# A change to a kernel

A Trainium2 kernel in raw Bass. Each change is traced through the code before it is run; then its result is given, and at the end why.

## The inputs

From the reference program:

~~~python
D_MODEL = 1024
BATCH = 1
SEQ = 256
DEPTH = 2
PLE_DIM = 256
ROPE_THETA = 10000.0
EPS = 1e-6
NEG_INF = -1e30
HEAD_DIM = 64
A_HEADS = 8
A_KV_GROUPS = 2
A_CMP_LEN = 32
A_CMP_STRIDE = 16
A_CMP_HIDDEN = 256
A_SEL_LEN = 64
A_TOPK = 16
A_WINDOW = 512
A_Q_CHUNK = 128
A_FORCE_BONUS = 1e4
B_HEADS = 8
B_KV_HEADS = 2
B_WINDOW = 128
B_BLOCK = 128
C_HEADS = 8
C_Q_RANK = 256
C_KV_RANK = 256
C_NOPE = 64
C_ROPE = 32
C_V = 64
C_Q_BLOCK = 128
D_FF = int(math.ceil(8 * D_MODEL / 3 / 256)) * 256
A_Q = A_HEADS * HEAD_DIM
A_KV = A_KV_GROUPS * HEAD_DIM
A_GATES = A_HEADS * 3
B_Q = B_HEADS * HEAD_DIM
B_KV = B_KV_HEADS * HEAD_DIM
IN_SIZES = (A_Q, A_KV, A_KV, A_KV, A_KV, A_KV, A_KV, A_GATES, B_Q, B_KV, B_KV, C_Q_RANK, C_KV_RANK, C_ROPE)
IN_COLS = sum(IN_SIZES)
A_OUT = A_HEADS * HEAD_DIM
B_OUT = B_HEADS * HEAD_DIM
C_OUT = C_HEADS * C_V
MEM_LEN = 256
CONV_WIDTH = 4
SSD_D_INNER = D_MODEL
SSD_HEAD_DIM = 64
SSD_HEADS = SSD_D_INNER // SSD_HEAD_DIM
SSD_GROUPS = 2
def setup_inputs(seed=0):
    out = dict(first_inputs(seed))
    for name, value in second_inputs(seed + 1).items():
        if name != "x":
            out[name + "_2"] = value
    return out
def setup_inputs(seed=0):
    import zlib
    import numpy as np
    out = dict(_drawn_inputs(seed))
    spreads = {}
    factors = {'a_cmp_pos_k': 5.27,
     'b_sinks': 5.005,
     'c_q_norm': 5.286,
     'c_kv_norm': 3.265,
     'ple_norm': 3.438,
     'norm_xattn_2': 8.0,
     'norm_mem_2': 8.0,
     'norm_ffn_2': 7.651,
     'norm_final_2': 8.698,
     'ssd_conv_b_2': 3.256,
     'ssd_norm_2': 4.419,
     'ml_conv_b_2': 4.407,
     'ml_i_bias_2': 64.0,
     'ml_norm_2': 7.428,
     'hgrn_lb_logits_2': 8.0,
     'hgrn_norm_2': 6.205}
    for name, (base, spread) in spreads.items():
        noise = np.random.default_rng([zlib.crc32(name.encode()), seed]).standard_normal(out[name].shape)
        drawn = base * np.exp(spread * noise) if base else spread * noise
        out[name] = __import__('jax').numpy.asarray(drawn.astype(out[name].dtype))
    for name, factor in factors.items():
        out[name] = (out[name] * factor).astype(out[name].dtype)
    return out
~~~

## The kernel

This version passes the check below. Parts that the changes do not touch are left out, as marked.

~~~python
from contextlib import ExitStack, contextmanager
import numpy as np
import concourse.bass as bass
from concourse import mybir
F32 = mybir.dt.float32
F32R = mybir.dt.float32r
I32 = mybir.dt.int32
U32 = mybir.dt.uint32
ALU = mybir.AluOpType
ACT = mybir.ActivationFunctionType
AX = mybir.AxisListType.X
P = 128
D = 1024
KT = D // P
T = 256
MT = T // P
DEPTH = 2
EPS = 1e-6
NEG = -1e30
HD = 64
BLK = 512
# ... lines 22 to 25 left out
N_CMP = (T - 32) // 16 + 1
# ... lines 27 to 29 left out
PE_HEADS, PE_KEYS, PE_TOP = 8, 128, 16
SLOTS_PER_TOKEN = PE_HEADS * PE_TOP
ROWS = 8
PER_GROUP = 2
# ... lines 34 to 39 stand in the diff
def columns(*sizes):
    at, out = 0, {}
    for name, n in sizes:
# ... lines 43 to 47 left out
P2, P2_W = columns(("norm_mix", KT), ("norm_xattn", KT), ("norm_mem", KT), ("norm_ffn", KT),
# ... lines 49 to 51 left out
                   ("lb_logits", DEPTH * KT), ("hgrn_norm", KT))
# ... lines 53 to 71 left out
        self.eng, self.sem, self.n = eng, sem, 0
# ... lines 73 to 87 left out
    def __init__(self, k, ph, start, without=0):
        self.k, self.ph = k, ph
        self.first, self.last = ph.first_chunk, k.next_chunk - without
# ... lines 91 to 143 left out
    def sem(self, what):
        if what not in self.sems:
            self.sems[what] = self.kern.nc.alloc_semaphore(name=f"{self.name}_{what}_{self.kern.n_phases}")
        return self.sems[what]
# ... lines 148 to 157 left out
class Kernel:
    def __init__(self, nc, dram, stack):
        self.nc, self.dram, self.stack = nc, dram, stack
        self.n_phases = self.n_parts = 0
        self.stream, self.stream_at, self.next_chunk = STREAM_1, 0, 0
        self.layer = None
# ... lines 164 to 170 left out
        self.x = sb("x", [P, MT, D])
        self.hT, hT_offset = sb_placed("hT", [P, KT, T])
        self.par = sb("par", [P, PAR_W])
        self.gain_row = sb("gain_row", [P, D])
# ... lines 175 to 184 left out
        self.stat = sb("stat", [P, 8, 64])
        self.unit = sb("unit", [P, 2])
        self.stage_index = sb("stage_index", [P, MT * SLOTS_PER_TOKEN], U32)
# ... lines 188 to 190 left out
        self.ps = stack.enter_context(nc.psum_tensor("ps", [P, 8, BLK], F32))
# ... lines 192 to 219 left out
    def phase(self, name):
        with ExitStack() as stack:
            ph = Phase(self, name, stack)
            yield ph
        self.n_phases += 1
    @contextmanager
    def engines(self, ph):
        nc = self.nc
        with nc.Block(no_gpsimd_drain=True) as block:
            yield block
        for s in ph.sems.values():
            nc.gpsimd.sem_clear(s)
        for s in self.cleared:
            nc.release_semaphore(s)
        self.cleared = list(ph.sems.values())
    def uses_before(self, v):
        s = v % SLOTS
        if self.layer is not None:
            return self.layer * USES_1[s] + v // SLOTS
        return (DEPTH * USES_1[s] if self.stream is STREAM_2 else 0) + v // SLOTS
# ... lines 240 to 242 left out
    def load_ahead(self, sp, ph, first=None, end=None):
        end = self.next_chunk if end is None else end
        for v in range(ph.first_chunk if first is None else first, end):
            a = v + SLOTS
            s = a % SLOTS
            if self.layer is not None:
                if a < CHUNKS_1:
                    source, uses = self.layer * CHUNKS_1 + a, self.uses_before(a)
                elif a >= VIRTUAL_1:
                    source, uses = (self.layer + 1) * CHUNKS_1 + (a - VIRTUAL_1), (self.layer + 1) * USES_1[s]
                else:
                    continue
            elif a < CHUNKS_2:
                source, uses = DEPTH * CHUNKS_1 + a, self.uses_before(a)
# ... lines 257 to 259 left out
            sp.dma_start(self.ring[:, s, :], self.dram["stream"][source]
                         ).then_inc(self.ring_full[s], 16)
        if self.layer is not None and end == CHUNKS_1:
            for a in range(max(CHUNKS_1 + SLOTS, VIRTUAL_1), VIRTUAL_1 + SLOTS):
                s = a % SLOTS
                sp.wait_ge(self.ring_free[s], (self.layer + 1) * USES_1[s])
                sp.dma_start(self.ring[:, s, :], self.dram["stream"][(self.layer + 1) * CHUNKS_1 + (a - VIRTUAL_1)]
                             ).then_inc(self.ring_full[s], 16)
    def linear_tok(self, pe, ph, lin, xT, widths=None, split=None, turned=None, between={}):
        for n in range(lin.n):
            self.linear_group(pe, ph, lin, xT, False, widths, split, n, turned, between)
    def linear_T(self, pe, ph, lin, xT, split=None, turned=None, between={}):
        for n in range(lin.n):
            self.linear_group(pe, ph, lin, xT, True, None, split, n, turned, between)
    def linear_group(self, pe, ph, lin, xT, feature_major, widths, split, n, turned=None, between={}):
# ... lines 275 to 332 left out
    def take(self, eng, ph, lin, n, release=True):
        g = lin.group0 + n
        eng.wait_ge(ph.sem("pair_done"), g + 1)
        block = n * lin.k + lin.k - 1
# ... lines 337 to 341 left out
        for _ in range(count):
# ... lines 343 to 356 left out
    def rstd_vector_before(self, dve, ph, link, ss, ms, width, tag=""):
        ins = dve.tensor_scalar(ms, ss, 1.0 / width, EPS, ALU.mult, ALU.add)
        ins.then_inc(ph.sem("mean_ready" + tag), 1)
    def rstd_scalar(self, act, ph, link, ms, y, tag="", turn=1):
        act.wait_ge(ph.sem("mean_ready" + tag), turn)
        act.activation(y, ms, ACT.Sqrt).then_inc(ph.sem("rough_ready" + tag), 1)
    def rstd_vector_after(self, dve, ph, link, ms, y, t, tag="", turn=1):
        dve.wait_ge(ph.sem("rough_ready" + tag), turn)
        link(dve.reciprocal(y, y))
        link(dve.tensor_tensor(t, y, y, ALU.mult))
        link(dve.tensor_tensor(t, t, ms, ALU.mult))
        link(dve.tensor_scalar(t, t, -0.5, 1.5, ALU.mult, ALU.add))
        link(dve.tensor_tensor(y, y, t, ALU.mult))
class Turned:
    def __init__(self, ph, sources, parts, diag=None, tag="mix_"):
# ... lines 372 to 375 left out
    def bank(self, i):
# ... lines 377 to 394 left out
    def make_high(self, act):
        for i in range(2 * self.groups):
            act.wait_ge(self.turned, i // 2 + 1)
            gain = self.sources[i // KT][1]
            act.activation(self.high[:, i, :], self.bank(i), ACT.Copy, scale=gain[:, i % KT:i % KT + 1]).then_inc(self.high_ready, 1)
# ... lines 400 to 405 left out
class Norm(Turned):
    def __init__(self, ph, x, gain, parts, diag, junk=None, tag="norm_", stat=0):
        super().__init__(ph, [(x, gain)], parts, diag[:, 0:MT * P].rearrange("p (m t) -> p m t", m=MT), tag)
        self.ph, self.x, self.tag = ph, x, tag
        flat = lambda a: self.kern.ps[:, a:a + 2, :].rearrange("p a b -> p (a b)")
        self.junk = junk or (flat(0), flat(2))
        self.ss, self.ms, self.y, self.t = (self.kern.stat[:, i, stat:stat + MT] for i in range(4))
        self.squares_summed = ph.sem(tag + "squares_summed")
    def squares(self, act):
        act.activation(self.junk[0], self.x[:, 0, :], ACT.Square, accum_out=self.ss[:, 0:1]).then_inc(self.squares_summed, 1)
        self.kern.rstd_scalar(act, self.ph, None, self.ms, self.y, self.tag)
# ... lines 417 to 423 left out
class LateNorm:
    HALF = KT // 2
    def __init__(self, ph, x, gain, parts, junk, tag, stat=0):
        self.ph, self.kern, self.x, self.gain, self.high, self.low, self.junk, self.tag = ph, ph.kern, x, gain, parts[0], parts[1], junk, tag
        self.ss, self.ms, self.y, self.t = (self.kern.stat[:, i, stat:stat + MT] for i in range(4))
        self.x_added, self.turned, self.high_ready, self.split_ready, self.squares_summed, self.root_ready = (
            ph.sem(tag + what) for what in ("x_added", "turned", "high_ready", "split_ready", "squares_summed", "root_ready"))
    def bank(self, i):
# ... lines 432 to 434 left out
    def turn(self, pe, half):
        pe.wait_ge(self.x_added, half + 1)
# ... lines 437 to 441 left out
    def make_high(self, act, half):
        for i in self.tiles(half):
            act.wait_ge(self.turned, i // 2 + 1)
            act.activation(self.high[:, i, :], self.bank(i), ACT.Copy, scale=self.gain[:, i:i + 1]).then_inc(self.high_ready, 1)
# ... lines 446 to 450 left out
    def squares(self, act):
        act.wait_ge(self.x_added, 2)
        act.activation(self.junk[0], self.x[:, 0, :], ACT.Square, accum_out=self.ss[:, 0:1]).then_inc(self.squares_summed, 1)
        self.kern.rstd_scalar(act, self.ph, None, self.ms, self.y, self.tag)
# ... lines 455 to 460 left out
def last_norm_phase(k, name):
    with k.phase(name) as ph:
        ss, ms, y, t = (k.stat[:, i, 0:MT] for i in range(4))
        junk, _ = k.at(0, 2, D)
        with k.engines(ph) as block:
            @block.scalar
            def _(act):
                act.activation(junk[:, 0, :], k.x[:, 0, :], ACT.Square, accum_out=ss[:, 0:1]).then_inc(ph.sem("squares_summed"), 1)
                k.rstd_scalar(act, ph, None, ms, y)
            @block.vector
            def _(dve):
                link = Chain(dve, ph.sem("dve_chain"))
                link(dve.tensor_tensor_reduce(junk[:, 1, :], k.x[:, 1, :], k.x[:, 1, :], 1.0, 0.0, ALU.mult, ALU.add, ss[:, 1:2]))
                dve.wait_ge(ph.sem("squares_summed"), 1)
                k.rstd_vector_before(dve, ph, link, ss, ms, D)
                k.rstd_vector_after(dve, ph, link, ms, y, t)
                for m in range(MT):
                    dve.scalar_tensor_tensor(out=k.x[:, m, :], in0=k.x[:, m, :], scalar=y[:, m:m + 1], in1=k.gain_row[:],
                                             op0=ALU.mult, op1=ALU.mult)
def constants_phase(k):
    with k.phase("constants") as ph:
# ... lines 482 to 491 left out
        with k.engines(ph) as block:
            @block.sync
            def _(sp):
                sp.dma_start(posi, k.dram["positions"]).then_inc(ph.sem("positions_loaded"), 16)
                sp.dma_start(freq, k.dram["freq"]).then_inc(ph.sem("freq_loaded"), 16)
                sp.dma_start(k.x[:], k.dram["x"]).then_inc(ph.sem("x_loaded"), 16)
                sp.dma_start(k.par[:], k.dram["params"][0]).then_inc(ph.sem("par_loaded"), 16)
                for s in range(SLOTS):
                    sp.dma_start(k.ring[:, s, :], k.dram["stream"][s]).then_inc(k.ring_full[s], 16)
                sp.wait_ge(ph.sem("x_loaded"), 16)
                sp.wait_ge(ph.sem("par_loaded"), 16)
            @block.gpsimd
            def _(pool):
                link = Chain(pool, ph.sem("pool_chain"))
                for tile, value in ((k.ident, 0.0), (k.ones, 1.0), (k.causal, 0.0), (k.band, 0.0),
                                    (k.cmp_mask, 0.0), (k.row_valid, 1.0), (k.upper, 1.0),
                                    (k.upper_add, 0.0), (k.chunk_upper, 1.0), (k.unit, 1.0)):
                    link.note(pool.memset(tile[:], value))
                link.sync()
                pool.sem_inc(ph.sem("unit_set"), 1)
                def select(tile, op, fill, base, pattern, channel):
                    link(pool.affine_select(out=tile, in_=tile, compare_op=op, fill=fill, base=base,
                                            pattern=pattern, channel_multiplier=channel))
                select(k.ident[:], ALU.not_equal, 1.0, 0, [[-1, P]], 1)
                select(k.causal[:], ALU.is_ge, NEG, P, [[-1, 2 * P]], 1)
                select(k.band[:], ALU.is_ge, NEG, P, [[-1, 2 * P]], 1)
                select(k.band[:], ALU.is_gt, NEG, 0, [[1, 2 * P]], -1)
                select(k.cmp_mask[:], ALU.is_ge, NEG, -31, [[P, MT], [-16, N_CMP]], 1)
                select(k.row_valid[:], ALU.is_ge, 0.0, -31, [[P, MT]], 1)
                select(k.upper[:], ALU.is_ge, 0.0, 0, [[1, P]], -1)
                select(k.upper_add[:], ALU.is_ge, NEG, 0, [[1, P]], -1)
                select(k.chunk_upper[:], ALU.is_ge, 0.0, 0, [[1, P]], -1)
                select(k.chunk_upper[:, HD:P], ALU.is_ge, 0.0, -HD, [[0, HD]], 1)
            @block.vector
            def _(dve):
                link = Chain(dve, ph.sem("dve_chain"))
                dve.wait_ge(ph.sem("positions_loaded"), 16)
                dve.wait_ge(ph.sem("freq_loaded"), 16)
                link(dve.tensor_copy(pos, posi))
                link(dve.tensor_tensor(ang, bc(pos.unsqueeze(2), [P, MT, 48]), bc(freq.unsqueeze(1), [P, MT, 48]), ALU.mult))
                link(dve.tensor_scalar(turns, ang, float(1 / (2 * np.pi)), None, ALU.mult))
                link(dve.tensor_copy(turnsi, turns))
                link(dve.tensor_copy(turns, turnsi))
                for part in two_pi:
                    link(dve.scalar_tensor_tensor(out=ang, in0=turns, scalar=-part, in1=ang, op0=ALU.mult, op1=ALU.add))
                for sign, op in ((-1.0, ALU.is_gt), (1.0, ALU.is_lt)):
                    link(dve.tensor_scalar(red, ang, float(-sign * np.pi), float(sign * 2 * np.pi), op, ALU.mult))
                    link(dve.tensor_tensor(ang, ang, red, ALU.add))
                pi = float(np.nextafter(np.float32(np.pi), np.float32(0)))
                link(dve.tensor_scalar(ang, ang, pi, -pi, ALU.min, ALU.max))
                link(dve.tensor_scalar(red, ang, -1.0, None, ALU.mult))
                link(dve.tensor_tensor(red, red, ang, ALU.max))
                link(dve.tensor_scalar(red, red, -1.0, float(np.pi / 2), ALU.mult, ALU.add))
                dve.sem_inc(ph.sem("angles_ready"), 1)
            @block.scalar
            def _(act):
                act.wait_ge(ph.sem("angles_ready"), 1)
                act.activation(k.rope[:, 0], red, ACT.Sin)
                act.activation(k.rope[:, 1], ang, ACT.Sin)
                act.wait_ge(ph.sem("unit_set"), 1)
                k.root_table(act)
def rotate(dve, link, x, out, cos, sin, t1, t2):
    _, mt, heads, width = x.shape
    half = width // 2
# ... lines 556 to 581 left out
        self.oT_low, _ = k.at_parts(a, 3, 4, T)
# ... lines 583 to 590 left out
        self.win, _ = k.at(ARENA - 32 * 4 * N_CMP, 32, 4 * N_CMP)
# ... lines 592 to 609 left out
        self.merged_low, _ = k.at_parts(shared, KT, T)
# ... lines 611 to 613 left out
        self.merged_high, _ = k.at_parts(0, KT, T)
        self.heads_high, b = k.at_parts(24 * T, 3, 4, T)
        assert b <= shared - 3 * 4 * T
def project_phase(k, z):
    with k.phase("project") as ph:
# ... lines 619 to 629 left out
        with k.engines(ph) as block:
            @block.sync
            def _(sp):
                k.load_ahead(sp, ph)
                if k.layer == 0:
                    sp.dma_start(k.gain_row[:], k.dram["gain_rows"][0]).then_inc(ph.sem("gain_loaded"), 16)
                    sp.wait_ge(ph.sem("gain_loaded"), 16)
# ... lines 637 to 664 left out
            def _(pool):
                pool.memset(z.win[0:HD, :, 2 * N_CMP:n4], 0.0).then_inc(ph.sem("windows_padded"), 1)
                pool.memset(z.win[HD:P, :, 0:2 * N_CMP], 0.0).then_inc(ph.sem("windows_padded"), 1)
            @block.vector
            def _(dve):
# ... lines 670 to 692 left out
                for n in range(1, gates.n):
                    split.low_for(dve, gates, n)
                    for i in range(2 * (n - 1), min(2 * n, 7)):
                        bank = k.turned(dve, ph, "heads", i, [6, 7])
# ... lines 697 to 703 left out
                for g in range(2):
                    steps = z.kvcT[:, g, :].rearrange("p (n s) -> p s n", s=16)
                    for a in range(2):
                        for kv in range(2):
                            rows, at = slice(HD * kv, HD * kv + HD), (2 * kv + g) * N_CMP
# ... lines 709 to 734 left out
def latent_phase(k, z):
    with k.phase("latent") as ph:
        w1, qup, kvup = ph.linear("cmp_w1", grouped=False), ph.linear("q_up"), ph.linear("kv_up")
        cos, sin = k.rope[:, 0, :, 32:48], k.rope[:, 1, :, 32:48]
        ss, ms, y, t = (k.stat[:, i, 0:4] for i in range(4))
# ... lines 740 to 743 left out
        with k.engines(ph) as block:
            @block.sync
            def _(sp):
                k.load_ahead(sp, ph)
            @block.scalar
            def _(act):
                link = Chain(act, ph.sem("act_chain"))
                for m in range(MT):
                    for j in range(2):
                        link(act.activation(z.cn[:, m, j], z.cqkv[:, m, j], ACT.Square,
                                            accum_out=ss[:, 2 * m + j:2 * m + j + 1]))
# ... lines 755 to 775 left out
            def _(dve):
# ... lines 777 to 781 left out
                for i in range(2):
                    bank = k.turned(dve, ph, "latents", i, [4, 5])
# ... lines 784 to 814 left out
                for i in range(8):
                    bank = k.turned(dve, ph, "c", i, [4, 5])
                    dst = (z.qcT if i < 4 else z.kcT)[0:96, 2 * (i % 4):2 * (i % 4) + 2, :]
                    dve.tensor_copy(dst.rearrange("p a t -> p (a t)"), bank[0:96, :]).then_inc(ph.sem("c_copied"), 1)
# ... lines 819 to 861 left out
        self.mask, self.coef, self.sink, self.add = mask, coef, sink, add
# ... lines 863 to 1020 left out
def back_phase(k, z):
    with k.phase("back") as ph:
# ... lines 1023 to 1025 left out
        g, _ = k.at(a, MT, D)
# ... lines 1027 to 1029 left out
        p_low, _ = k.at_parts(z.shared, 2, T)
# ... lines 1031 to 1045 left out
        half = KT // 2
        with k.engines(ph) as block:
            @block.sync
            def _(sp):
                k.load_ahead(sp, ph, end=ffn_in.chunk0)
                sp.wait_ge(ph.sem("merged_split"), 2)
                sp.wait_ge(ph.sem("pair_done"), w_out.group0 + 2)
                sp.dma_start(pT, k.dram["pT"][k.layer]
                             ).then_inc(ph.sem("p_loaded"), 16)
                k.load_ahead(sp, ph, ffn_in.chunk0, gate.chunk0)
                sp.wait_ge(gate_norm.split_ready, KT)
                sp.dma_start(k.par[:], k.dram["params"][k.layer + 1]
                             ).then_inc(ph.sem("par_loaded"), 16)
                k.load_ahead(sp, ph, gate.chunk0)
                sp.wait_ge(ph.sem("par_loaded"), 16)
            @block.tensor
            def _(pe):
# ... lines 1063 to 1072 left out
                k.linear_tok(pe, ph, w_out, (z.merged_high, z.merged_low), split=split, between={
                    (0, 0): lambda pe: pe.wait_ge(ph.sem("merged_split"), 1),
                    (0, half): lambda pe: pe.wait_ge(ph.sem("merged_split"), 2),
# ... lines 1076 to 1263 left out
        h_high, _ = k.at_parts(a, KT, T)
# ... lines 1265 to 1282 left out
def even_mixer_phase(k, z):
    with k.phase("even_mixer") as ph:
# ... lines 1285 to 1300 left out
        ss, ms, y, t = (k.stat[:, i, 8:12] for i in range(4))
# ... lines 1302 to 1304 left out
        with k.engines(ph) as block:
            @block.sync
            def _(sp):
                k.load_ahead(sp, ph)
            @block.tensor
            def _(pe):
                def rows(s):
# ... lines 1312 to 1377 left out
            def _(pool):
                pool.memset(z.xbcT[:, :, 0:3], 0.0).then_inc(ph.sem("padded"), 1)
                pool.memset(z.xmT[:, :, 0:3], 0.0).then_inc(ph.sem("padded"), 1)
            @block.scalar
            def _(act):
# ... lines 1383 to 1406 left out
                def squares(m):
                    act.wait_ge(ph.sem("y_ready"), m + 1)
                    for g in range(G):
                        link.note(act.activation(k.gain_row[:, g * BLK:(g + 1) * BLK], z.ya[:, m, g * BLK:(g + 1) * BLK], ACT.Square,
                                                 accum_out=ss[:, 2 * m + g:2 * m + g + 1]))
                    link.sync()
                    act.sem_inc(ph.sem("squares_summed"), 1)
# ... lines 1414 to 1437 left out
                for i in range(4):
                    bank = k.turned(act, ph, "x", i, [6, 7])
# ... lines 1440 to 1442 left out
                bank = k.turned(act, ph, "x", 4, [6, 7])
                act.activation(z.bmat.rearrange("p a b -> p (a b)"), bank[:, 0:G * P], ACT.Copy).then_inc(ph.sem("x_copied"), 1)
# ... lines 1445 to 1462 left out
            def _(dve):
# ... lines 1464 to 1474 left out
                def mask(s):
# ... lines 1476 to 1479 left out
                    rows = flat(6).rearrange("p (h l) -> p h l", l=P)
# ... lines 1481 to 1488 left out
                def take_own(s):
                    c, g = steps[s]
                    dve.wait_ge(ph.sem("own_done"), s + 1)
                    half = z.ya[:, c, g * BLK:(g + 1) * BLK]
# ... lines 1493 to 1552 left out
                for g in range(G):
                    link(dve.tensor_tensor(z.yoff.rearrange("p (h d) -> p h d", h=8), k.ps[:, 6 + g, :].rearrange("p (h d) -> p h d", h=8),
                                           bc(z.ecs[:, 8 * g:8 * g + 8].unsqueeze(2), [P, 8, HD]), ALU.mult))
                    half = z.ya[:, 1, g * BLK:(g + 1) * BLK]
# ... lines 1557 to 1564 left out
def mlstm_phase(k, z):
    with k.phase("mlstm") as ph:
        H, DH = 4, 256
# ... lines 1568 to 1582 left out
        ss, ms, y, t = (st(16 + i) for i in range(4))
# ... lines 1584 to 1586 left out
        with k.engines(ph) as block:
            @block.sync
            def _(sp):
                k.load_ahead(sp, ph)
# ... lines 1591 to 1628 left out
            def _(pool):
                pool.memset(v[:, :, :, DH:DH + 1], 1.0).then_inc(ph.sem("ones_column"), 1)
            @block.vector
            def _(dve):
# ... lines 1633 to 1647 left out
                rows = [k.ps[:, 4 + c, :].rearrange("p (h s) -> p h s", h=H) for c in range(MT)]
# ... lines 1649 to 1789 left out
        mix_low, _ = k.at_parts(at, KT * len(sources), T)
# ... lines 1791 to 1795 left out
            def _(sp):
                k.load_ahead(sp, ph)
            @block.tensor
            def _(pe):
                mix.turn(pe)
                k.linear_tok(pe, ph, lin, (mix_high, mix_low), split=split, turned=mix)
            @block.scalar
            def _(act):
                split.first_high(act, 1)
                mix.make_high(act)
                split.high_for(act, lin, 1)
                k.root_table(act)
            @block.vector
            def _(dve):
                split.first_low(dve, 1)
                mix.make_low(dve)
                add_to_x(k, dve, ph, lin, split)
# ... lines 1813 to 1821 left out
        self.kd, _ = k.at(a, MT, 8, P)
        self.fT, a = k.at(a, KT, T)
        self.state, _ = k.at(a, 3, 8, P)
# ... lines 1825 to 1835 left out
def odd_mixer_phase(k, z):
    with k.phase("odd_mixer") as ph:
# ... lines 1838 to 1852 left out
        ss, ms, y, t = (k.stat[:, i, 0:16].rearrange("p (m h) -> p m h", m=MT) for i in range(4))
        jobs = [[(z.e1[:, 4 * j + i, m * P:(m + 1) * P], i * P) for i in range(4)] for m in range(MT) for j in range(2)]
        LOCAL, CARRIED = (6, 0, 2), (4, 6, 0)
        with k.engines(ph) as block:
            @block.sync
            def _(sp):
                k.load_ahead(sp, ph)
            @block.tensor
            def _(pe):
# ... lines 1862 to 1887 left out
                for c in range(3):
                    rows, m = slice(HD * (c % 2), HD * (c % 2) + HD), c // 2
# ... lines 1890 to 1904 left out
            def _(pool):
                link = Chain(pool, ph.sem("pool_chain"))
                link(pool.memset(z.reset, 1.0))
                link(pool.memset(z.reset.rearrange("p (c l) -> p c l", l=HD)[:, :, 0:1], 0.0))
                pool.sem_inc(ph.sem("reset_ready"), 1)
            @block.scalar
            def _(act):
# ... lines 1912 to 1957 left out
                for i in range(4):
                    bank = k.turned(act, ph, "kd", i, [4, 5])
# ... lines 1960 to 1968 left out
                for m in range(MT):
                    act.wait_ge(ph.sem("y_ready"), m + 1)
                    for h in range(8):
                        link.note(act.activation(z.kT[:, h, m * P:(m + 1) * P], z.y[:, m, h * P:(h + 1) * P], ACT.Square,
                                                 accum_out=ss[:, m, h:h + 1]))
# ... lines 1974 to 1977 left out
            def _(dve):
# ... lines 1979 to 1997 left out
                def carry(c):
                    dve.wait_ge(ph.sem("carried_done"), c)
                    rows = slice(HD * (c % 2), HD * (c % 2) + HD)
                    o = z.y[rows, c // 2, :]
                    link(dve.tensor_tensor(o, flat(CARRIED[c - 1])[rows, :], o, ALU.add))
                def finish(m):
                    k.rstd_vector_after(dve, ph, link, ms[:, m], y[:, m], t[:, m], turn=m + 1)
                    heads = z.y[:, m, :].rearrange("p (h d) -> p h d", h=8)
                    link(dve.tensor_tensor(heads, gated[:, m, :].rearrange("p (h d) -> p h d", h=8),
                                           bc(y[:, m].unsqueeze(2), [P, 8, P]), ALU.mult))
# ... lines 2008 to 2067 left out
def cross_attention(k, layer):
# ... lines 2069 to 2074 left out
    x_high, _ = k.at_parts(a, KT, T)
    o_high, a = k.at_parts(a, KT, T)
    spare, _ = k.at(a, 3 * D)
# ... lines 2078 to 2083 left out
    bank = lambda m: 4 + 2 * m
    flat = lambda m: k.ps[:, bank(m):bank(m) + 2, :].rearrange("p a b -> p (a b)")
    with k.phase("xa") as ph:
# ... lines 2087 to 2089 left out
        mem_norm = Norm(ph, memory, k.p2("norm_mem"), (mem_high, mem_low), spare[:, 2 * P:4 * P],
                        junk=(spare[:, D:2 * D], spare[:, 2 * D:3 * D]), tag="mem_", stat=32)
        with k.engines(ph) as block:
            @block.sync
            def _(sp):
                sp.dma_start(memory, k.dram["mem"]).then_inc(ph.sem("mem_loaded"), 16)
                k.load_ahead(sp, ph)
            @block.tensor
            def _(pe):
# ... lines 2099 to 2104 left out
                def turn(m):
                    pe.wait_ge(ph.sem("probs_scaled"), m + 1)
                    for i in range(2):
                        for h in range(4):
                            last = pe.transpose(k.ps[:, bank(m) + i, h * P:(h + 1) * P], probs[:, m, h, i * P:(i + 1) * P], k.ident[:])
# ... lines 2110 to 2153 left out
            def _(act):
                link = Chain(act, ph.sem("act_chain"))
                def exps(m):
                    act.wait_ge(ph.sem("max_ready"), m + 1)
                    for h in range(4):
                        link.note(act.activation(probs[:, m, h, :], flat(m)[:, h * T:(h + 1) * T], ACT.Exp, bias=nmax[:, m, h:h + 1],
                                                 scale=T ** -0.5, accum_out=sums[:, m, h:h + 1]))
# ... lines 2161 to 2167 left out
                norm.squares(act)
# ... lines 2169 to 2172 left out
                mem_norm.squares(act)
# ... lines 2174 to 2186 left out
                for m in range(MT):
                    act.wait_ge(ph.sem("probs_turned"), m + 1)
                    act.activation(probsT[:, m].rearrange("p a h q -> p a (h q)"), k.ps[:, bank(m):bank(m) + 2, :], ACT.Copy
# ... lines 2190 to 2231 left out
class Peer:
    def __init__(self, k):
        a = 0
        self.xt, a = k.at(a, MT, D)
        self.index, a = k.at(a, MT * SLOTS_PER_TOKEN)
        self.gates, a = k.at(a, MT * SLOTS_PER_TOKEN)
# ... lines 2238 to 2249 left out
        self.dots, a = k.at(a, ROWS)
        self.acts, a = k.at(a, ROWS)
        self.weights, a = k.at(a, ROWS)
        self.diag, a = k.at(a, ROWS, P)
# ... lines 2254 to 2256 left out
        self.rows, a = k.at(a, 4, 2 * D)
# ... lines 2258 to 2276 left out
    def keys(self, dve, link, u, which):
        m, h, n = UNITS[u]
        self.top16(dve, link, [(self.scores[:, m, 2 * h + j, :], self.best[:, j, :], self.raw[:, j, :]) for j in which])
# ... lines 2280 to 2308 left out
        link(dve.scalar_tensor_tensor(out=self.index[:, slots], in0=self.part[:, 0, 0:n * PE_TOP], scalar=float(PE_KEYS),
                                      in1=self.part[:, 1, 0:n * PE_TOP], op0=ALU.mult, op1=ALU.add))
# ... lines 2311 to 2340 left out
def unit_step(g):
    u = max(u for u in range(len(UNITS)) if UNIT_FROM[u] <= g * PER_GROUP)
    route = ROUTE_IN_8 if UNITS[u][2] == 1 else ROUTE_IN_16
    return u, route.get(g - UNIT_FROM[u] // PER_GROUP, []) if u + 1 < len(UNITS) else []
def pair_of(g):
    return g % 4 if g < 10 else (4, 5, 6, 7, 2, 3, 0, 1)[(g - 10) % 8]
def peer(k, layer):
    z = Peer(k)
    subkeys = k.dram["stream"][DEPTH * CHUNKS_1 + CHUNKS_2 + layer]
    table = k.dram[f"experts{layer}"]
    dots, acts, diag, gates, staged = z.dots, z.acts, z.diag, z.gates, k.stage_index
    half = GROUPS // MT
    with k.phase("peer") as ph:
        lq = ph.linear("peer_q")
# ... lines 2355 to 2360 stand in the diff
        rows += [late[:, r, :] for r in range(4)]
        row_of = [PER_GROUP * pair_of(s // PER_GROUP) + s % PER_GROUP for s in range(GROUPS * PER_GROUP)]
        use_of = [row_of[:s].count(row_of[s]) for s in range(GROUPS * PER_GROUP)]
        with k.engines(ph) as block:
            @block.sync
            def _(sp):
                sp.dma_start(k.gain_row[:], k.dram["gain_rows"][1 + layer]).then_inc(ph.sem("gain_loaded"), 16)
                sp.dma_start(z.subkeys, subkeys).then_inc(ph.sem("subkeys_loaded"), 16)
                if layer + 1 < DEPTH:
                    sp.wait_ge(norm.split_ready, KT)
                    sp.dma_start(k.par[:], k.dram["params"][DEPTH + layer + 1]).then_inc(ph.sem("par_loaded"), 16)
                    sp.wait_ge(ph.sem("par_loaded"), 16)
                else:
                    sp.wait_ge(ph.sem("rows_gained"), MT)
                    sp.dma_start(k.gain_row[:], k.dram["gain_rows"][3]).then_inc(ph.sem("last_gain_loaded"), 16)
                    sp.wait_ge(ph.sem("last_gain_loaded"), 16)
                if first + SLOTS < CHUNKS_2:
                    for s in range((GROUPS - 1) * PER_GROUP, GROUPS * PER_GROUP):
                        row = row_of[s]
                        sp.wait_ge(k.gathered[row], 16 * (layer + 1) * row_of.count(row))
                for c in range(8):
                    a = first + c + SLOTS
                    if a >= CHUNKS_2:
# ... lines 2384 to 2394 stand in the diff
                          ).then_inc(ph.sem("iota_ready"), 1)
                last_group = {}
                for g in range(GROUPS):
                    pair = pair_of(g)
                    if g * PER_GROUP in UNIT_FROM:
                        pool.wait_ge(ph.sem("routed"), UNIT_FROM.index(g * PER_GROUP) + 1)
                    if pair in last_group:
                        before = last_group[pair]
                        pool.wait_ge(ph.sem("rows_used"), before + 1)
                        if before % 2 == 1:
                            pool.wait_ge(ph.sem("row_added"), (before + 1) // 2)
# ... lines 2406 to 2411 left out
                    for s in range(g * PER_GROUP, (g + 1) * PER_GROUP):
                        pool.indirect_dma_start(rows[row_of[s]], None, table, bass.IndirectOffsetOnAxis(ap=staged[:, s:s + 1], axis=0)
                                                ).then_inc(k.gathered[row_of[s]], 16)
            @block.vector
            def _(dve):
# ... lines 2417 to 2427 left out
                dve.wait_ge(ph.sem("gain_loaded"), 16)
                for m in range(MT):
                    dve.scalar_tensor_tensor(out=z.xt[:, m, :], in0=k.x[:, m, :], scalar=norm.y[:, m:m + 1], in1=k.gain_row[:],
# ... lines 2431 to 2438 stand in the diff
                                                 ALU.mult, ALU.add, dots[:, r:r + 1]).then_inc(ph.sem("dots_done"), 1)
                def weigh(g):
                    first_slot, r = g * PER_GROUP, g * PER_GROUP % ROWS
                    dve.wait_ge(ph.sem("gelu_done"), g + 1)
                    if g >= ROW_GROUPS:
# ... lines 2444 to 2458 stand in the diff
                    for i in parts_now:
                        z.part_of_routing(dve, ph, link, u + 1, i, staged)
                    dot(g)
# ... lines 2462 to 2474 stand in the diff
                def queries(n):
                    pair, free = k.take(act, ph, lq, n)
                    link(act.activation(z.qT.rearrange("p a t -> p (a t)"), pair.rearrange("p a b -> p (a b)"), ACT.Copy))
# ... lines 2478 to 2501 left out
                def gelu(g):
                    r = g * PER_GROUP % ROWS
                    act.wait_ge(ph.sem("dots_done"), (g + 1) * PER_GROUP)
                    if g >= ROW_GROUPS:
                        act.wait_ge(ph.sem("weighted"), g - ROW_GROUPS + 1)
                    act.activation(acts[:, r:r + PER_GROUP], dots[:, r:r + PER_GROUP], ACT.Gelu).then_inc(ph.sem("gelu_done"), 1)
                def diagonals(g):
                    act.wait_ge(ph.sem("weighted"), g + 1)
                    if g >= ROW_GROUPS:
                        act.wait_ge(ph.sem("rows_used"), g - ROW_GROUPS + 1)
                    for s in range(g * PER_GROUP, (g + 1) * PER_GROUP):
                        if s % 4 == 3:
# ... lines 2514 to 2519 stand in the diff
                n_copies = [0]
                for c in range(1, 3):
                    split.chunk_high(act, first + c)
# ... lines 2523 to 2534 left out
                for g in range(GROUPS):
# ... lines 2536 to 2543 left out
                    if g == 11:
                        scores(3)
# ... lines 2546 to 2556 stand in the diff
                    k.linear_piece(pe, ph, lq, (z.x_high, k.hT_low), split, n, ks, fs, norm if n == 0 else None, done)
                def some_scores(m, js, n_ready):
# ... lines 2559 to 2570 left out
                def add_rows(g):
                    m = g // half
                    bank = 6 if m == 0 else 0
                    pe.wait_ge(ph.sem("diag_ready"), diags_by(g))
                    for s in range(g * PER_GROUP, (g + 1) * PER_GROUP):
                        if s % 4 == 3:
# ... lines 2577 to 2583 stand in the diff
                pe.wait_ge(ph.sem("subkeys_loaded"), 16)
                some_scores(0, range(0, 2), 1)
                queries(0, fs=range(2, 4))
                some_scores(0, range(2, 4), 2)
# ... lines 2588 to 2594 stand in the diff
                    if g == 5:
                        scores(2)
                    if g == 9:
                        scores(3)
def diags_by(g):
    return (g + 1) * PER_GROUP - (g + 1) // 2
def second_stack(k):
    even, odd = TilesEven(k), TilesOdd(k)
    for layer in range(DEPTH):
        if layer % 2 == 0:
            even_mixer_phase(k, even)
            mlstm_phase(k, even)
            mixer_out_phase(k, "even_out", [even.ya, even.yb], [k.p2("ssd_norm"), k.p2("ml_norm")], "ev_out", at=0, spare=even.shared)
        else:
            odd_mixer_phase(k, odd)
# ... lines 2610 to 2616 stand in the diff
        k = Kernel(nc, dram, stack)
        constants_phase(k)
        for layer in range(DEPTH):
            k.layer = layer
            first_layer(k)
        k.layer = None
# ... lines 2623 to 2634 stand in the diff
    kk, n = w.shape
    if n % BLK:
        w = np.concatenate([w, np.zeros((kk, BLK - n % BLK), w.dtype)], axis=1)
# ... lines 2638 to 2649 left out
def layer_chunks(i, a):
# ... lines 2651 to 2655 left out
    both = np.stack([gate.reshape(D, FF_T // 2, 256), up.reshape(D, FF_T // 2, 256)], axis=2).reshape(D, -1)
# ... lines 2657 to 2666 left out
    small = np.concatenate([cut["kpe"], cut["g"].reshape(D, 8, 3).transpose(0, 2, 1).reshape(D, 24)], axis=1)
# ... lines 2668 to 2675 left out
def second_chunks(a):
    w = a["ev_w_in_2"][0]
    z, xbc, dt, xm, og, ig, fg = np.split(w, np.cumsum([D, 1536, 16, D, D, 4])[:6], axis=1)
    attend = lambda i: [chunked(a["xa_wq_2"][i]), chunked(a["xa_wkv_2"][i][:, :D]), chunked(a["xa_wkv_2"][i][:, D:]),
                        chunked(a["xa_wo_2"][i]), chunked(a["peer_wq_2"][i])]
    q, f, v, g = np.split(a["od_w_in_2"][0], 4, axis=1)
    subkeys = [a["peer_subkeys_2"][i].reshape(16, PE_KEYS, P).transpose(2, 0, 1).reshape(1, P, CHUNK) for i in range(DEPTH)]
# ... lines 2683 to 2689 left out
    for i in range(DEPTH):
# ... lines 2691 to 2695 left out
    arrays = {"mem": a["mem_2"][0].reshape(MT, P, D).transpose(1, 0, 2)}
    for i in range(DEPTH):
        arrays[f"experts{i}"] = np.concatenate([a["peer_u_2"][i], a["peer_v_2"][i]], axis=1)
    return parts, params, arrays
def kernel(**inputs):
# ... lines 2701 to 2704 left out
    layers = [layer_chunks(i, a) for i in range(DEPTH)]
# ... lines 2706 to 2709 left out
    arrays = {
# ... lines 2711 to 2713 left out
        "pT": a["p"][:, 0].transpose(0, 2, 1).reshape(DEPTH, 2, P, T).transpose(0, 2, 1, 3),
        "params": np.stack([wide(p) for p in [p for _, p in layers] + second_params]),
        "gain_rows": np.stack([every(v) for v in (a["final_norm"], a["norm_ffn_2"][0], a["norm_ffn_2"][1], a["norm_final_2"])]),
# ... lines 2717 to 2721 left out
    dram = {n[3:]: nc.dram_tensor(n, v.shape, mybir.dt.from_np(v.dtype), kind="ExternalInput").ap() for n, v in arrays.items()}
    dram["out"] = nc.dram_tensor("out", (P, MT, D), F32, kind="ExternalOutput").ap()
    build(nc, dram)
    result = run_bass_kernel_spmd(nc, [arrays], core_ids=[0]).results[0]["out"]
    return result.transpose(1, 0, 2).reshape(1, T, D)
~~~

## The check

Each version is built for the chip and then run in the instruction-level simulator with its race detector on. The run must end, and the outputs must be finite and agree with the reference within bounds. A version can fail by a data race, a semaphore race, a deadlock, NaN or inf, wrong values, a read of memory that it has not written, or a refusal by the build. The simulator fills memory that was never written with NaN and refuses most reads of bytes that still belong to an earlier tile.

## Change 1, to the kernel above

~~~diff
--- before.py
+++ after.py
@@ -34,6 +34,8 @@
 ROW_GROUPS = ROWS // PER_GROUP
 ROW_BUFFERS = 16
 GROUPS = MT * SLOTS_PER_TOKEN // PER_GROUP
+PE_GROUPS = GROUPS - 2
+ADDED = PE_GROUPS // 2 + PER_GROUP * (GROUPS - PE_GROUPS)
 UNITS = [(0, 0, 1), (0, 1, 1)] + [(m, h, 2) for m in range(MT) for h in range(0, 8, 2) if (m, h) != (0, 0)]
 UNIT_SLOTS = 2 * PE_TOP
 UNIT_FROM = [m * SLOTS_PER_TOKEN + h * PE_TOP for m, h, _ in UNITS] + [MT * SLOTS_PER_TOKEN]
@@ -2355,6 +2357,8 @@
         split = Split(k, ph, z.split_start)
         first = ph.first_chunk
         slot = [(first + c) % SLOTS for c in range(8)]
+        last_layer = layer == DEPTH - 1
+        final = lambda m: [k.stat[:, i, 48 + m:49 + m] for i in range(4)]
         norm = Norm(ph, k.x, k.p2("norm_ffn"), (z.x_high, k.hT_low), z.rows[:, 0, :])
         rows = [z.rows[:, r, :] for r in range(4)] + [k.ring[:, slot[c], :] for c in range(8)]
         late, _ = k.at(z.late_start, 4, 2 * D)
@@ -2384,11 +2388,16 @@
                         continue
                     if c >= 0:
                         g = max(g for g in range(GROUPS) if pair_of(g) == 2 + c // 2)
-                        sp.wait_ge(ph.sem("rows_used"), g + 1)
-                        sp.wait_ge(ph.sem("row_added"), (g + 1) // 2)
+                        sp.wait_ge(ph.sem("rows_used"), min(g + 1, PE_GROUPS))
+                        sp.wait_ge(ph.sem("row_added"), (g + 1) // 2 if g < PE_GROUPS else ADDED)
                     sp.wait_ge(k.ring_free[slot[c]], k.uses_before(a))
                     sp.dma_start(k.ring[:, slot[c], :], k.dram["stream"][DEPTH * CHUNKS_1 + a]
                                  ).then_inc(k.ring_full[slot[c]], 16)
+                if last_layer:
+                    for m in range(MT):
+                        sp.wait_ge(ph.sem("last_rows"), m + 1)
+                        sp.dma_start(k.dram["out"][:, m, :], k.x[:, m, :]).then_inc(ph.sem("stored"), 16)
+                    sp.wait_ge(ph.sem("stored"), 16 * MT)
             @block.gpsimd
             def _(pool):
                 pool.iota(z.iota, pattern=[[1, PE_TOP]], base=0, channel_multiplier=0, allow_small_or_imprecise_dtypes=True
@@ -2431,8 +2440,8 @@
                                              op0=ALU.mult, op1=ALU.mult).then_inc(ph.sem("rows_gained"), 1)
                 z.part_of_routing(dve, ph, link, 0, 7, staged)
                 dve.wait_ge(ph.sem("rows_gained"), MT)
-                def dot(g):
-                    for s in range(g * PER_GROUP, (g + 1) * PER_GROUP):
+                def dot(g, which=0):
+                    for s in range(g * PER_GROUP, (g + 1) * PER_GROUP) if which == 0 else [g * PER_GROUP + which - 1]:
                         row, r = row_of[s], s % ROWS
                         dve.wait_ge(k.gathered[row], 16 * (layer * row_of.count(row) + use_of[s] + 1))
                         dve.tensor_tensor_reduce(rows[row][:, 0:D], rows[row][:, 0:D], z.xt[:, s // SLOTS_PER_TOKEN, :], 1.0, 0.0,
@@ -2444,15 +2453,31 @@
                         dve.wait_ge(ph.sem("diag_ready"), diags_by(g - ROW_GROUPS))
                     dve.tensor_tensor(z.weights[:, r:r + PER_GROUP], acts[:, r:r + PER_GROUP], gates[:, first_slot:first_slot + PER_GROUP], ALU.mult
                                       ).then_inc(ph.sem("weighted"), 1)
-                    if g % 2 == 1:
-                        s = first_slot + 1
+                    if g >= PE_GROUPS:
+                        mine = [first_slot, first_slot + 1]
+                    else:
+                        mine = [first_slot + 1] if g % 2 == 1 else []
+                    for s in mine:
                         x = k.x[:, s // SLOTS_PER_TOKEN, :]
                         dve.wait_ge(ph.sem("weighted"), g + 1)
                         if s > 3:
-                            dve.wait_ge(ph.sem("row_added"), s // 4)
-                        dve.scalar_tensor_tensor(out=x, in0=rows[row_of[s]][:, D:2 * D], scalar=z.weights[:, r + 1:r + 2], in1=x,
+                            dve.wait_ge(ph.sem("row_added"), s // 4 if g < PE_GROUPS else PE_GROUPS // 2 + s - PE_GROUPS * PER_GROUP)
+                        dve.scalar_tensor_tensor(out=x, in0=rows[row_of[s]][:, D:2 * D], scalar=z.weights[:, s % ROWS:s % ROWS + 1], in1=x,
                                                  op0=ALU.mult, op1=ALU.add).then_inc(ph.sem("row_added"), 1)
-                for g in range(GROUPS):
+                def finish(m):
+                    ss, ms, y, t = final(m)
+                    k.rstd_vector_before(dve, ph, link, ss, ms, D, f"last{m}")
+                    k.rstd_vector_after(dve, ph, link, ms, y, t, f"last{m}")
+                    dve.wait_ge(ph.sem("last_gain_loaded"), 16)
+                    dve.scalar_tensor_tensor(out=k.x[:, m, :], in0=k.x[:, m, :], scalar=y, in1=k.gain_row[:],
+                                             op0=ALU.mult, op1=ALU.mult).then_inc(ph.sem("last_rows"), 1)
+                def sum_rows(m):
+                    bank, g = (6, half) if m == 0 else (0, PE_GROUPS)
+                    dve.wait_ge(ph.sem("rows_used"), g)
+                    dve.wait_ge(ph.sem("row_added"), g // 2 if m == 0 else ADDED - PER_GROUP)
+                    dve.tensor_tensor(k.x[:, m, :], k.ps[:, bank:bank + 2, :].rearrange("p a b -> p (a b)"), k.x[:, m, :], ALU.add
+                                      ).then_inc(ph.sem("rows_summed"), 1)
+                for g in range(GROUPS - 1):
                     if g in LOW_AT:
                         split.chunk_low(dve, first + LOW_AT[g])
                     u, parts_now = unit_step(g)
@@ -2462,13 +2487,19 @@
                     if g >= 1:
                         weigh(g - 1)
                     if g == half + 1:
-                        dve.wait_ge(ph.sem("rows_used"), half)
-                        dve.wait_ge(ph.sem("row_added"), half // 2)
-                        dve.tensor_tensor(k.x[:, 0, :], k.ps[:, 6:8, :].rearrange("p a b -> p (a b)"), k.x[:, 0, :], ALU.add)
+                        sum_rows(0)
+                    if g == half + 5 and last_layer:
+                        dve.wait_ge(ph.sem("last_squares"), 1)
+                        finish(0)
+                dot(GROUPS - 1, 1)
+                weigh(GROUPS - 2)
+                sum_rows(1)
+                dot(GROUPS - 1, 2)
+                dve.wait_ge(ph.sem("rows_summed"), 2)
                 weigh(GROUPS - 1)
-                dve.wait_ge(ph.sem("rows_used"), GROUPS)
-                dve.wait_ge(ph.sem("row_added"), GROUPS // 2)
-                dve.tensor_tensor(k.x[:, 1, :], k.ps[:, 0:2, :].rearrange("p a b -> p (a b)"), k.x[:, 1, :], ALU.add)
+                if last_layer:
+                    dve.wait_ge(ph.sem("last_squares"), 2)
+                    finish(1)
             @block.scalar
             def _(act):
                 link = Chain(act, ph.sem("act_chain"))
@@ -2514,6 +2545,15 @@
                             continue
                         r = s % ROWS
                         act.activation(diag[:, r, :], k.ident[:], ACT.Copy, scale=z.weights[:, r:r + 1]).then_inc(ph.sem("diag_ready"), 1)
+                def squares(m):
+                    ss, ms, y, t = final(m)
+                    act.wait_ge(ph.sem("rows_summed"), m + 1)
+                    if m == 1:
+                        act.wait_ge(ph.sem("row_added"), ADDED)
+                    act.activation(k.ps[:, 6:8, :].rearrange("p a b -> p (a b)"), k.x[:, m, :], ACT.Square, accum_out=ss
+                                   ).then_inc(ph.sem("last_squares"), 1)
+                    act.wait_ge(ph.sem("last_squares"), m + 1)
+                    k.rstd_scalar(act, ph, None, ms, y, f"last{m}")
                 norm.squares(act)
                 split.chunk_high(act, first)
                 norm.make_high(act)
@@ -2546,11 +2586,14 @@
                     u, parts_now = unit_step(g)
                     if 3 in parts_now:
                         exponentials(u + 1)
+                    if g == half + 3 and last_layer:
+                        squares(0)
                     gelu(g)
-                    if g >= 1:
+                    if 1 <= g <= PE_GROUPS:
                         diagonals(g - 1)
-                diagonals(GROUPS - 1)
                 k.root_table(act)
+                if last_layer:
+                    squares(1)
             @block.tensor
             def _(pe):
                 def queries(n, ks=range(KT), fs=range(4), done=True):
@@ -2577,7 +2620,7 @@
                             continue
                         for n in range(2):
                             last = pe.matmul(k.ps[:, bank + n, :], diag[:, s % ROWS, :], rows[row_of[s]][:, D + n * BLK:D + (n + 1) * BLK],
-                                             start=(s % SLOTS_PER_TOKEN == 0), stop=(s % SLOTS_PER_TOKEN == SLOTS_PER_TOKEN - 2))
+                                             start=(s % SLOTS_PER_TOKEN == 0), stop=(s in (half * PER_GROUP - 2, PE_GROUPS * PER_GROUP - 2)))
                     last.then_inc(ph.sem("rows_used"), 1)
                 norm.turn(pe)
                 queries(0, fs=range(0, 2), done=False)
@@ -2588,7 +2631,7 @@
                 some_scores(1, range(0, 4), 2)
                 queries(1)
                 scores(1)
-                for g in range(GROUPS):
+                for g in range(PE_GROUPS):
                     add_rows(g)
                     if g < 8:
                         queries(2 + g // 4, ks=range(2 * (g % 4), 2 * (g % 4) + 2))
@@ -2610,7 +2653,6 @@
             mixer_out_phase(k, "odd_out", [odd.y], [k.p2("hgrn_norm")], "od_out", at=0, spare=2 * D)
         cross_attention(k, layer)
         peer(k, layer)
-    last_norm_phase(k, "final_norm")
     assert k.stream_at == len(STREAM_2) and k.next_chunk == CHUNKS_2
 def build(nc, dram):
     with ExitStack() as stack:
@@ -2623,12 +2665,6 @@
         last_norm_phase(k, "first_final_norm")
         k.stream, k.stream_at, k.next_chunk = STREAM_2, 0, 0
         second_stack(k)
-        with k.phase("store") as ph:
-            with k.engines(ph) as block:
-                @block.sync
-                def _(sp):
-                    sp.dma_start(dram["out"], k.x[:]).then_inc(ph.sem("stored"), 16)
-                    sp.wait_ge(ph.sem("stored"), 16)
 def rows_of(w, order=None):
     return w.reshape(w.shape[0] // P, P, w.shape[1]).transpose(1, 0, 2)
 def chunked(w):
~~~

### Trace

1. Hunks in order.
 - Constants: GROUPS = 2·128/2 = 128, so PE_GROUPS = 126 and ADDED = 63 + 4 = 67.
 - `last_layer` and `final(m)`: columns 48 and 49 of `k.stat`, rows 0 to 3.
 - Sync queue: waits on `rows_used` are capped at 126 and those on `row_added` may be 67; two stores of `k.x` to `out` are added, behind `last_rows`.
 - `dot` gains `which`.
 - `weigh` adds all rows of groups 126 and 127 on the Vector engine; `finish` and `sum_rows` are new.
 - Vector loop: shortened to 127 trips, with a hand-written tail.
 - Scalar: `squares(m)` is new, with PSUM banks 6 and 7 as junk; it is called at g = half + 3 and after the loop; diagonals stop at group 125.
 - Tensor: `stop` at slots 126 and 250; the loop runs 126 trips.
 - The final norm phase and the store phase are removed.

2. `row_added` counts. For g < 126 only odd g adds, with s = 2g + 1: g = 1 has s = 3 and no wait; g = 3 has s = 7 and waits 1; g = 125 has s = 251 and waits 62, then makes it 63. Group 126 has s = 252 and 253, waiting 63 + 0 and 63 + 1, leaving 65. Group 127 has s = 254 and 255, waiting 65 and 66, leaving 67 = ADDED. `sum_rows(1)` waits ADDED − 2 = 65, which holds after `weigh(126)`. The counts agree.

3. `rows_used` counts. `add_rows` runs for g = 0 to 125, one increment each, ending at 126. `sum_rows(0)` waits 64 and reads banks 6 and 7; `sum_rows(1)` waits 126 and reads banks 0 and 1. On the sync queue, pair 2 is last used at g = 126 ((126−10)%8 = 4) and pair 3 at 127, so c = 0 to 3 wait for 126 and 67. Pairs 4 and 5 end at 122 and 123, waiting 123 and 61, then 124 and 62. The Vector engine's last row reads for groups 126 and 127 are covered by 67. All values are reachable.

4. Does dropping two diagonal calls starve a wait? `weigh(127)` waits `diag_ready` ≥ diags_by(123) = 248 − 62 = 186. Scalar makes diagonals for groups 0 to 125, total diags_by(125) = 252 − 63 = 189. The last `add_rows(125)` asks for exactly 189. Nothing starves. Slot 250 is the last PE slot of token tile 1 (251 is skipped as 251 % 4 = 3), so its `stop` lands on the last matmul of that accumulation.

5. Vector tail. `dot(127, 1)` handles s = 254; `weigh(126)` waits `gelu_done` ≥ 127, given by `gelu(126)`, which needs 254 `dots_done` from groups up to 126. Then `sum_rows(1)`, `dot(127, 2)` for s = 255 makes `dots_done` 256, and `gelu(127)` follows. `weigh(127)` updates `x[:, 1]` only after `rows_summed` ≥ 2, so the read-modify-write of the same row by `sum_rows(1)` is ordered. For layer 0 this tail ends without a cycle.

6. `squares` operands. Junk is PSUM banks 6 and 7 in fp32 from Scalar; the Trainium skill's PSUM page allows 4-byte writes from that engine. Do they collide with another engine? `rows_summed` ≥ 1 follows the read of banks 6 and 7 by `sum_rows(0)`, and the later matmuls go to bank 0 and 1. `ss` is written by `accum_out` before `last_squares` rises, and Vector waits on it. `y` and `t` are written before use. The junk accesses close on `act.wait_ge(ph.sem("rows_summed"), m + 1)`.

7. Who unblocks whom at layer 1, near half = 64? Scalar at g = 67: `if g == half + 3 and last_layer: squares(0)` stands before `gelu(g)`. Inside `squares(0)`, the last call is `k.rstd_scalar(act, ph, None, ms, y, f"last{m}")`, whose first line is `act.wait_ge(ph.sem("mean_ready" + tag), turn)`, i.e. `mean_readylast0` ≥ 1. The only printed increment of that name is `ins.then_inc(ph.sem("mean_ready" + tag), 1)` in `rstd_vector_before`, called from `finish(0)`.

8. When does Vector reach `finish(0)`? Its loop trip is `dot(g)`, then `weigh(g - 1)`, then the two special cases.
 - g = 65: `weigh(64)`, then `sum_rows(0)` raises `rows_summed` to 1.
 - g = 66: `weigh(65)` waits `gelu_done` ≥ 66, given by `gelu(65)`.
 - g = 67: `weigh(66)` waits `gelu_done` ≥ 67, given by Scalar's `gelu(66)` in trip 66, before `squares(0)`.
 - g = 68: `dot(68)`, then `weigh(67)` waits `gelu_done` ≥ 68. The 68th increment is `gelu(67)`, which stands behind `squares(0)` in Scalar's program.
 - g = 69: only here does `finish(0)` come, after `weigh(68)`.
 So Scalar at trip 67 waits for Vector's trip 69, and Vector at trip 68 waits for Scalar's `gelu(67)`.

9. Can anything break the cycle? `gelu_done` is incremented only in `gelu`, one per group. The left-out lines at the head of the Scalar loop (old 2536 to 2543) are unseen; an early `gelu` there is not printed, and the printed `gelu(g)` stands after `squares(0)`. On the Vector side no printed line puts `finish(0)` earlier, and the lines around `dot(g)` and `weigh(g - 1)` are printed without a gap. Each engine takes its own instruction stream in order; the skill's PSUM page calls the ScalarE and VectorE queues strict FIFO, so `gelu(67)` cannot pass the wait. The cycle holds on every schedule.

10. The remaining places. `squares(1)` comes after the Scalar loop, with Vector's `finish(1)` after `weigh(127)`: Scalar waits `row_added` ≥ 67, Vector then waits `last_squares` ≥ 2, sends `mean_readylast1`, and Scalar answers. That pair has no intervening `gelu`, so it would complete. `finish` waits `last_gain_loaded`, which the sync queue raises when layer + 1 = DEPTH, and the overwritten gains were released by `rows_gained` ≥ MT. The stores wait for `last_rows`, and `stored` reaches 32, matching `16 * MT`.

11. Weighing. Counts, PSUM use and the new operands close for layer 0, so no earlier failure appears there. In layer 1's `peer` phase, Scalar stops in `squares(0)` on `mean_readylast0` and Vector stops in `weigh(67)` on `gelu_done` ≥ 68; Tensor, GpSimd and Sync then starve behind them. The forecast is a deadlock, certain from the printed lines.

Verdict before the run: it deadlocks (chance of passing: 3 in 100).

### Result

The version deadlocked.

~~~text
DeadlockException: Deadlock detected!
simulate(): machine quiescent with 41 timeline(s) still parked — deadlock:
  Core 0: DVE waits for ACT, ACT waits for DVE.
  Core 0: DVE is stuck at I-24099 (Event
~~~

## Trying a fix

Steps 7 to 9 found it: the message's DVE is Vector in `weigh(67)`, its ACT is Scalar in `squares(0)`; the text after I-24099 is cut. `finish(0)` must precede any need for `gelu(67)`, so it moves to trip half + 3. `squares(1)` has no such slip.

~~~diff
--- before.py
+++ after.py
@@ -2489,5 +2489,5 @@
                     if g == half + 1:
                         sum_rows(0)
-                    if g == half + 5 and last_layer:
+                    if g == half + 3 and last_layer:
                         dve.wait_ge(ph.sem("last_squares"), 1)
                         finish(0)
~~~

In trip 67 Vector's `weigh(66)` needs only `gelu(66)`, which Scalar issues before `squares(0)`. `finish(0)` then sends `mean_readylast0`, gets the root and frees `gelu(67)`. `rows_summed` is already 1 from trip 65. Counts and operands stay the same. The remaining risk is a wait in the left-out lines, or a race in the new tail or in the columns of `k.stat` that the deadlock hid; a pass is likely. Chance of passing: 86 in 100.

The patched version passed the check.

The pass confirms that moving `finish(0)` to trip 67 cures the circular wait; the patched version was not run on a chip. It gives up the two-trip gap before `finish(0)`. "Must precede" is too strong: `squares(0)` at `half + 5` also parts the cycle. "Needs only `gelu(66)`" is false: `weigh(66)` also waits for `diag_ready` ≥ 95, which `diagonals(65)` brings to 99.

## Why change 1 failed

The rule that decides the case is in the code: each engine meets its waits in program order, and neither `mean_readylast0` nor `gelu_done` has another printed increment. Before the change `last_norm_phase` held this handshake in a phase of its own, with no `gelu` between the two halves. A chip would hang too: the Trainium skill's debugging page lists unsatisfiable semaphore waits as a cause (not run on one).

The trace in hindsight. Steps 7 and 8 decided it: they set Scalar's trip 67 wait against Vector's trip 69 call, with `weigh(67)` between them. The recounted values hold: `row_added` 63, 65 and 67, `diags_by` 186 and 189, pairs 2 and 3 last used at 126 and 127, `gelu_done` 67 and 68.

Step 6 rested partly on unseen lines: the printed Tensor loop runs only `add_rows` after trip 9, but the head of Scalar's loop and the body of Vector's `part_of_routing` are not printed in full, so that they leave banks 6 and 7 alone is not shown. Step 9 named its own gap, the head of the Scalar loop; the result settles that nothing there breaks the cycle. The pass supports the counts of steps 2 to 5, since the patched version leaves those lines alone.

To carry over. When a handshake that crosses two engines is inserted into a software-pipelined loop, place both halves on the trip axis and check that neither engine must pass, before its own half, a wait met only by work queued behind the other's half.
